# A change to a kernel

A Trainium2 kernel in raw Bass. Each change is traced through the code before it is run; then its result is given, and at the end why.

## The inputs

From the reference program:

~~~python
D_MODEL = 1024
BATCH = 1
SEQ = 256
DEPTH = 2
GRID_W = 64
CTX_LEN = 256
N_MIXERS = 2
N_A_LAYERS = (DEPTH + 1) // 2
N_B_LAYERS = DEPTH // 2
D_FF = 2816
N_MOD = 9
EPS = 1e-6
ROPE_BASE = 10000.0
Q_BLOCK = 128
NEG_INF = -1e30
A_HEADS = 8
A_HEAD_DIM = 64
A_V_DIM = 2 * A_HEAD_DIM
A_QKV_COLS = 3 * A_HEADS * A_V_DIM
A_WIDTH = A_HEADS * A_V_DIM
B_Q_HEADS = 16
B_KV_HEADS = 4
B_HEAD_DIM = 64
B_GROUP = B_Q_HEADS // B_KV_HEADS
B_QKV_COLS = (B_Q_HEADS + 2 * B_KV_HEADS) * B_HEAD_DIM
B_WIDTH = B_Q_HEADS * B_HEAD_DIM
WINDOW = 128
BAND_BLOCK = 128
HEAD_DIM = 64
NORM_EPS = 1e-6
RWKV_HEADS = 8
RWKV_WIDTH = RWKV_HEADS * HEAD_DIM
RWKV_DECAY_RANK = 64
RWKV_ICLR_RANK = 64
RWKV_GATE_RANK = 128
RWKV_GN_EPS = 64e-5
NSA_Q_HEADS = 8
NSA_KV_GROUPS = 2
NSA_CMP_LEN = 32
NSA_CMP_STRIDE = 16
NSA_CMP_HIDDEN = 256
NSA_SEL_BLOCK = 64
NSA_SEL_TOPN = 16
NSA_WINDOW = 512
NSA_FORCE_SCORE = 1e9
SWA_Q_HEADS = 8
SWA_KV_HEADS = 2
SWA_WINDOW = 128
REL_BUCKETS = 32
PEER_HEADS = 8
def setup_inputs(seed=0):
    out = dict(first_inputs(seed))
    for name, value in second_inputs(seed + 1).items():
        if name != "x":
            out[name + "_2"] = value
    return out
def setup_inputs(seed=0):
    import zlib
    import numpy as np
    out = dict(_drawn_inputs(seed))
    spreads = {}
    factors = {'b_q_gain': 6.371,
     'b_k_gain': 6.087,
     'b_sink': 8.0,
     'ln2_w_2': 3.203,
     'lnf_w_2': 2.844,
     'rwkv_k_k_2': 4.841,
     'rwkv_ln_w_2': 4.67,
     'rwkv_ln_b_2': 4.17,
     'nsa_pe_k_2': 7.796,
     'swa_sinks_2': 7.122}
    for name, (base, spread) in spreads.items():
        noise = np.random.default_rng([zlib.crc32(name.encode()), seed]).standard_normal(out[name].shape)
        drawn = base * np.exp(spread * noise) if base else spread * noise
        out[name] = __import__('jax').numpy.asarray(drawn.astype(out[name].dtype))
    for name, factor in factors.items():
        out[name] = (out[name] * factor).astype(out[name].dtype)
    return out
~~~

## The kernel

This version passes the check below. Parts that the changes do not touch are left out, as marked.

~~~python
import math
from contextlib import ExitStack
import numpy as np
import concourse.bass as bass
from concourse import mybir
P = 128
F32 = mybir.dt.float32
F32R = mybir.dt.float32r
U32 = mybir.dt.uint32
I32 = mybir.dt.int32
ALU = mybir.AluOpType
ACT = mybir.ActivationFunctionType
AX = mybir.AxisListType.X
D = 1024
DC = D // P
LAT, CTX = 256, 256
TOK = LAT + CTX
# ... lines 18 to 21 left out
HD = 64
# ... lines 23 to 29 left out
RC = RW // P
CH = 64
GN_EPS = 64e-5
DECAY = -math.exp(-0.5)
N_CMP, CMP_LEN, CMP_STRIDE = 15, 32, 16
# ... lines 35 to 47 left out
IN = dict(rw=0, nq=1792, nkc=2304, nvc=2432, nks=2560, nvs=2688, nkw=2816, nvw=2944, ngate=3072,
# ... lines 49 to 51 left out
def weight_plan():
    plan = []
    def add(name, layer, row, col, width=1):
        if len(plan) % W_TILE + width > W_TILE:
            while len(plan) % W_TILE:
                plan.append(None)
        plan.append((name, layer, row, col, width))
        plan.extend(["+"] * (width - 1))
# ... lines 60 to 77 left out
    def square(name, layer, cols, rows=D, abreast=1):
        for k in range(rows // P):
            for c in cols[:abreast]:
                add(name, layer, k * P, c)
        for c in cols[abreast:]:
            for k in range(rows // P):
                add(name, layer, k * P, c)
    ffn("pre", 0)
    align()
    square("a_w_qkv", 0, range(0, 2 * D, P), abreast=2)
    for half in range(2):
        for k in range(DC):
            add("a_w_qkv", 0, k * P, 2 * D + half * 512, 4)
    align()
    square("a_w_o", 0, range(0, D, P), abreast=4)
# ... lines 93 to 95 left out
    square("b_w_qkv", 0, range(0, D + 256, P), abreast=2)
    for k in range(DC):
        add("b_w_qkv", 0, k * P, D + 256, 2)
    align()
    square("b_w_o", 0, range(0, D, P), abreast=4)
    ffn("post", 1)
    align()
    for l in range(2):
        for n in MIX_ORDER:
            square("w_in", l, [n * P])
# ... lines 106 to 120 stand in the diff
        align()
        for m in range(DC):
            for i, name in enumerate(("w_br_a", "w_br_b", "w_br_c")):
                if i:
                    square("w_in", l, [IN["gates"] + i * D + m * P])
                square(name, l, [m * P], RW)
        square("w_out", l, range(0, D, P))
        for i in range(2 * PEER_H):
            square("peer_wq", l, [i * P])
# ... lines 130 to 155 left out
CONST_AT, N_CONST = columns([
# ... lines 157 to 166 left out
def constants():
# ... lines 168 to 186 left out
    pos = np.stack([t // 64, t % 64]).astype(np.float32)
# ... lines 188 to 204 left out
    fold = np.zeros((4, 2, N_CMP + 1, 2, N_CMP), np.float32)
# ... lines 206 to 219 left out
    def __init__(self, sem, unit=1):
        self.sem, self.unit, self.seen = sem, unit, {}
    def due(self, eng, n=1):
        self.seen[id(eng)] = self.seen.get(id(eng), 0) + n
        return self.unit * self.seen[id(eng)]
class Ring:
    def __init__(self, full, free, bufs):
        self.full, self.free, self.bufs = full, free, bufs
        self.claimed, self.taken = 0, 0
    def given_back(self, n=1):
        return max(self.claimed + n - len(self.bufs), 0)
    def filled(self, n=1):
        return self.taken + n
    def coming(self):
        return self.bufs[self.claimed % len(self.bufs)]
    def claim(self):
        self.claimed += 1
        return self.bufs[(self.claimed - 1) % len(self.bufs)]
    def take(self):
        self.taken += 1
        return self.bufs[(self.taken - 1) % len(self.bufs)]
def model_kernel(nc, wstream, adastream, cond, vecs, consts, onehots, tokens, peer_uv, out):
    ctx = ExitStack()
    with ctx:
        def sem(name):
            return ctx.enter_context(nc.semaphore(name))
        def sb(name, shape, dt=F32):
            return ctx.enter_context(nc.sbuf_tensor(name, shape, dt))
        def signal(name, unit=1):
            return Signal(sem(name), unit)
        def ring(name, bufs):
            return Ring(sem(name + "_full"), sem(name + "_free"), bufs)
        xT = sb("xT", [P, DC, TOK])
        hT = sb("hT", [P, DC, TOK])
# ... lines 254 to 262 left out
        with ExitStack() as split:
            def part(name, *shape):
                return split.enter_context(nc.sbuf_tensor(name, [P, *shape], F32R))
# ... lines 266 to 276 left out
        ps = ctx.enter_context(nc.psum_tensor("ps", [P, 8, 512], F32))
        def const(name, i=0, w=None):
            at, width = CONST_AT[name]
            w = w or width
            return cst[:, at + i * w:at + (i + 1) * w]
        def v(name, i=0, w=1):
            at = VEC_AT[name][0] + i
            return vec[:, at:at + w]
# ... lines 285 to 318 left out
        D_ = ring("psd", [ps[:, i, :] for i in range(4)])
        A_ = ring("psa", [ps[:, 4 + i, :] for i in range(4)])
# ... lines 321 to 336 left out
        class Weights:
            def __init__(self, pe):
                self.pe, self.at, self.owed, self.tile = pe, 0, 0, None
            def next(self, *key, width=1):
                while PLAN[self.at] in (None, "+"):
                    self.at += 1
                assert PLAN[self.at] == (*key, width), (PLAN[self.at], key, width)
                tile, b = divmod(self.at, W_TILE)
                if self.tile != tile:
                    self.pe.wait_ge(w_full[tile % W_SLOTS], 16 * (tile // W_SLOTS + 1))
                    if self.tile is not None:
                        self.owed += 1
                    self.tile = tile
                self.at += 1
                return wt[:, tile % W_SLOTS, b * P:(b + width) * P]
# ... lines 352 to 356 left out
        def make_mm(pe, W):
            def mm(o, lhsT, rhs, start=True, stop=True, inc=None, **kw):
                ins = pe.matmul(o, lhsT, rhs, start=start, stop=stop, **kw)
                if inc is not None:
                    ins.then_inc(inc, 1)
                elif W.owed and not start:
                    ins.then_inc(w_free, 1)
                    W.owed -= 1
                return ins
            return mm
        def pe_project(pe, W, mm, name, l, cols, T, ring_of, src, parts_ready=False):
# ... lines 368 to 385 left out
        def dve_part(dve, step, k, T, sq=hT, total=None):
# ... lines 387 to 399 left out
        def pe_parts(pe, mm, T, idle=0):
# ... lines 401 to 420 left out
        def act_squares(act, step, T):
            load_ln_exp(act)
            for k in range(DC):
                act.activation(hT[:, k, 0:T], xT[:, k, 0:T], ACT.Square).then_inc(sq_ready.sem, 1)
# ... lines 425 to 436 left out
        def dve_residual(dve, step, m, l, which, T, last, nxt=None):
# ... lines 438 to 467 left out
        def groups_of(name, layer, cols, col=0):
# ... lines 469 to 473 left out
        class SplitHi:
# ... lines 475 to 478 left out
            def ahead(self):
                if self.left:
# ... lines 481 to 484 left out
                    self.act.activation(hi, raw_group(g), ACT.Copy).then_inc(w_hi_ready.sem, 1)
# ... lines 486 to 504 left out
        class SplitWeights:
            def __init__(self, pe, W):
                self.pe, self.W, self.group, self.owed = pe, W, None, 0
            def next(self, *key, width=1):
                W = self.W
                while PLAN[W.at] in (None, "+"):
                    W.at += 1
                assert PLAN[W.at] == (*key, width), (PLAN[W.at], key)
                group, b = divmod(W.at, GROUP)
                if self.group != group:
                    self.pe.wait_ge(split_ring.full, split_ring.filled())
                    self.bufs = split_ring.take()
                    if self.group is not None:
                        self.owed += 1
                    self.group = group
                W.at += 1
                return [w[:, b * P:(b + width) * P] for w in self.bufs]
            def mm(self, o, pairs, start, stop, inc):
                for i, (a, b) in enumerate(pairs):
                    ins = self.pe.matmul(o, a, b, start=start and i == 0, stop=stop and i == len(pairs) - 1)
                if inc is not None:
                    ins.then_inc(inc, 1)
                elif self.owed and not start:
                    ins.then_inc(split_ring.free, 1)
                    self.owed -= 1
# ... lines 530 to 539 left out
        def pe_by_chunk(pe, SW, columns, T, key, before=lambda k: None):
# ... lines 541 to 560 left out
        def pe_split_project(pe, SW, name, cols, T, r, abreast=0, before=lambda k: None):
# ... lines 562 to 616 left out
        def dve_xn(dve, k, T):
            dve.tensor_tensor(hT[:, k, 0:T], xT[:, k, 0:T], rstd[:, 0:T], ALU.mult).then_inc(xn_ready.sem, 1)
# ... lines 619 to 634 left out
        def act_first_norm(act, step, groups, T):
            act_squares(act, step, T)
            weights = SplitHi(act, groups, 0, BEGUN)
            for k in range(DC):
# ... lines 639 to 641 left out
                act.activation(h_hi[:, k, 0:T], hT[:, k, 0:T], ACT.Copy).then_inc(h_hi_ready.sem, 1)
# ... lines 643 to 657 left out
        def dve_split_norm(dve, step, groups, l, sub, T, abreast=False):
            weights = SplitLo(dve, step, groups, BEGUN, BEGUN)
            dve.wait_ge(rstd_ready.sem, rstd_ready.due(dve))
            for k in range(DC + 2):
                if k < DC:
                    if k == DC - 1:
                        dve_scaled(dve, step, k, T, l, sub)
                    dve.tensor_tensor(hT[:, k, 0:T], hT[:, k, 0:T], rstd[:, 0:T], ALU.mult).then_inc(xn_ready.sem, 1)
# ... lines 666 to 683 left out
        def pe_ffn(pe, W, mm, which, l, T, idle=0, first=False):
# ... lines 685 to 713 left out
        def act_ffn(act, step, which, l, sub, T, following, first=False):
# ... lines 715 to 727 left out
            def hidden(j):
                act.wait_ge(raw_ready.sem, raw_ready.due(act))
                act.activation(hid_hi[:, j, 0:T], hid_raw[:, 0:T], ACT.Copy).then_inc(hid_hi_ready.sem, 1)
# ... lines 731 to 749 left out
        def dve_ffn(dve, step, which, l, sub, T, following, ada=(), nxt=None, first=False):
# ... lines 751 to 793 left out
        def pe_heads(pe, SW, mm, name, cols):
            n = len(cols)
            for i in range(n + 2):
# ... lines 797 to 805 left out
                if i >= 2:
# ... lines 807 to 809 left out
                    mm(D_.claim()[:, 0:LAT], const("rot"), qn).then_inc(D_.full, 1)
        def act_heads(act, step, n, weights):
            for i in range(n + 1):
                if i < n:
# ... lines 814 to 818 left out
                    act.activation(raw, bank, ACT.Copy).then_inc(raw_ring.full, 1)
# ... lines 820 to 859 left out
        def pe_a_qkv(pe, W, mm):
            SW = SplitWeights(pe, W)
            pe_heads(pe, SW, mm, "a_w_qkv", range(0, 2 * D, P))
            for half in range(2):
                pe.wait_ge(D_.free, D_.given_back(4))
                banks = [D_.claim() for _ in range(4)]
# ... lines 866 to 876 left out
        def dve_a_qkv(dve, step):
# ... lines 878 to 881 left out
            for half in range(2):
                for _ in range(DC // 2):
                    weights.ahead()
                for t in range(4):
                    dve.wait_ge(D_.full, D_.filled())
                    bank = D_.take()
                    dve.tensor_copy(vA[:, t, half * 512:(half + 1) * 512], bank).then_inc(D_.free, 1)
# ... lines 889 to 917 left out
        SA, SB, SN = Attention("a"), Attention("b"), Attention("n")
        def keys_of(q):
            return (0, TOK) if q < QT else (LAT, TOK)
        def pe_a_attend(pe, W, mm):
            n = len(A_UNITS)
            for i in range(n + LAG + 1):
                if i < n:
# ... lines 925 to 929 left out
                    for c in range(2):
                        r = slice(c * HD, (c + 1) * HD)
                        mm(s[:, c, 0:k1 - k0], qT[r, h, q * P:(q + 1) * P], kT[r, h, k0:k1],
                           inc=SA.scored if c else None)
# ... lines 934 to 953 left out
        def act_a_attend(act):
            n = len(A_UNITS)
            for i in range(n + LAG):
                if i >= LAG:
# ... lines 958 to 961 left out
                    act.activation(turned[u % 4][:, 0:w // P, :],
                                   turn_banks[u % 2][:, 0:w].rearrange("p (a b) -> p a b", b=P),
                                   ACT.Copy).then_inc(SA.kept, 1)
# ... lines 965 to 1017 left out
        def act_a_out(act, step):
            load_ln_exp(act)
            weights = SplitHi(act, with_next(groups_of("a_w_o", 0, D), ffn_groups("post", 0)), ahead=1)
            for h in range(A_HEADS + 2):
# ... lines 1022 to 1034 left out
                if h >= 2:
                    act.wait_ge(raw_ready.sem, raw_ready.due(act))
                    act.activation(h_hi[:, h - 2, :], oT[:, h - 2, :], ACT.Copy).then_inc(h_hi_ready.sem, 1)
# ... lines 1038 to 1080 left out
        def pe_b_qkv(pe, W, mm):
# ... lines 1082 to 1084 left out
            banks = [D_.claim() for _ in range(4)]
# ... lines 1086 to 1092 left out
            for g in range(B_KV):
                pe.wait_ge(D_.free, D_.given_back())
                r = slice(g % 2 * HD, (g % 2 + 1) * HD)
                mm(D_.claim(), const("sel", g % 2, P)[r, :], kB[r, g // 2, :]).then_inc(D_.full, 1)
# ... lines 1097 to 1147 left out
        def act_b_attend(act):
            n = len(B_PAIRS)
            for i in range(n + LAG):
                if i >= LAG:
                    u = i - LAG
                    act.wait_ge(SB.turned, u + 1)
                    act.activation(b_turned[u % 3], ps[:, 4:6].rearrange("p x (a b) -> p x a b", b=P),
                                   ACT.Copy).then_inc(SB.kept, 1)
# ... lines 1156 to 1232 left out
        def copy_out(dve, dst, w):
            dve.wait_ge(D_.full, D_.filled())
            bank = D_.take()
            dve.tensor_copy(dst, bank[:, 0:w]).then_inc(D_.free, 1)
# ... lines 1237 to 1254 left out
        ROWS = [slice(i * CH, (i + 1) * CH) for i in range(2)]
# ... lines 1256 to 1260 left out
        mix_ready = signal("mix_ready")
        level_ready, turned_ready = signal("level_ready"), signal("turned_ready")
        act_ready = signal("act_ready")
        to_act = signal("to_act")
# ... lines 1265 to 1267 left out
        def pe_rwkv_in(pe, W, mm, l):
            def project(n):
                pe_project(pe, W, mm, "w_in", l, [n * P], LAT, lambda _: D_, hT, parts_ready=n == MIX_ORDER[0])
# ... lines 1271 to 1277 left out
            pe.wait_ge(act_ready.sem, act_ready.due(pe))
# ... lines 1279 to 1284 left out
            pe.wait_ge(mix_ready.sem, mix_ready.due(pe))
# ... lines 1286 to 1290 left out
            pe.wait_ge(mix_ready.sem, mix_ready.due(pe))
# ... lines 1292 to 1294 left out
        def act_rwkv_in(act, step, l):
            act.wait_ge(to_act.sem, to_act.due(act))
            step(act.activation(zs[0:64, 12, :], zs[0:64, 12, :], ACT.Tanh))
            step(act.activation(zs[:, 13, :], zs[:, 13, :], ACT.Sigmoid))
            act.sem_inc(act_ready.sem, 1)
            for m in range(RC):
                for dst, bias in ((ld, "w0"), (iclr, "a0")):
                    act.wait_ge(A_.full, A_.filled())
                    bank = A_.take()
                    act.activation(dst[:, m], bank[:, 0:LAT], ACT.Sigmoid, bias=v(bias, l * RC + m)).then_inc(A_.free, 1)
            for m in range(RC):
                act.wait_ge(A_.full, A_.filled())
                bank = A_.take()
                act.activation(gate[:, m], bank[:, 0:LAT], ACT.Copy).then_inc(A_.free, 1)
            act.drain().then_inc(to_dve.sem, 1)
            load_ln_exp(act)
            act.wait_ge(to_act.sem, to_act.due(act))
# ... lines 1312 to 1321 left out
            act.wait_ge(to_act.sem, to_act.due(act))
            act_rsqrt(act, step, lcum, lcum, 1.0, 0.0)
            act.sem_inc(to_dve.sem, 1)
        def dve_rwkv_in(dve, step, l):
# ... lines 1326 to 1341 left out
            dve.sem_inc(to_act.sem, 1)
# ... lines 1343 to 1346 left out
            dve.sem_inc(mix_ready.sem, 1)
# ... lines 1348 to 1353 left out
            dve.sem_inc(to_act.sem, 1)
# ... lines 1355 to 1361 left out
            dve.sem_inc(to_act.sem, 1)
# ... lines 1363 to 1366 left out
            dve.sem_inc(mix_ready.sem, 1)
# ... lines 1368 to 1382 left out
        def pe_rwkv_core(pe, W, mm, l):
            def gram(a, b, t):
                pe.wait_ge(D_.free, D_.given_back(2))
                banks = [D_.claim() for _ in range(2)]
                for u in range(4):
                    for c in range(2):
                        x = slice(t * P + c * CH, t * P + (c + 1) * CH)
                        for g, r in enumerate(ROWS):
                            mm(banks[g][ROWS[c], u * CH:(u + 1) * CH], a[r, u, x], b[r, u, x],
                               inc=D_.full if u == 3 and c else None)
# ... lines 1393 to 1409 left out
            def turn(t, g):
                pe.wait_ge(mix_ready.sem, mix_ready.due(pe))
# ... lines 1412 to 1414 left out
            for level in range(1, LEVELS):
# ... lines 1416 to 1422 left out
                for t, g in CHAINS:
                    pe.wait_ge(act_ready.sem, act_ready.due(pe))
# ... lines 1425 to 1428 left out
            for t in range(2):
                for g in range(2):
                    pe.wait_ge(mix_ready.sem, mix_ready.due(pe))
                    by_rows(A_, LAK[t][g], lambda u, c, r: vtok[r, t, (2 * u + g) * HD:(2 * u + g + 1) * HD])
                pe.wait_ge(A_.free, A_.given_back(2))
                banks = [A_.claim() for _ in range(2)]
                for u in range(4):
                    for g in range(2):
                        f = slice((2 * u + g) * HD, (2 * u + g + 1) * HD)
                        for c, r in enumerate(ROWS):
                            mm(banks[c][ROWS[g], u * CH:(u + 1) * CH], atok[r, t, f], XT[t][g][r, u, :],
                               inc=A_.full if u == 3 and g else None)
            for t, g in CHAINS:
                pe.wait_ge(act_ready.sem, act_ready.due(pe))
                by_rows(A_, XT[t][g], lambda u, c, r: W1[t][g][r, u, :])
        def act_rwkv_core(act, step, l):
            for dst in (vtok, atok, btok, ktok):
                for t in range(2):
                    act.wait_ge(A_.full, A_.filled())
                    bank = A_.take()
                    act.activation(dst[:, t], bank, ACT.Copy).then_inc(A_.free, 1)
# ... lines 1450 to 1464 left out
            for t in range(2):
                for g in range(2):
                    rows_out(W1[t][g], act_ready)
                for c in range(2):
                    act.wait_ge(A_.full, A_.filled())
                    bank = A_.take()
                    act.activation(xat[:, :, t, c * CH:(c + 1) * CH],
                                   bank[:, 0:4 * CH].rearrange("p (u j) -> p u j", j=CH), ACT.Copy).then_inc(A_.free, 1)
            for t, g in CHAINS:
                rows_out(by_group(utok, t)[:, :, g, :])
        def dve_rwkv_core(dve, step, l):
# ... lines 1476 to 1500 left out
            for t in range(2):
                for g in range(2):
# ... lines 1503 to 1505 left out
                    dve.sem_inc(mix_ready.sem, 1)
                    level_of(t, g, 1)
                    dve.sem_inc(level_ready.sem, 1)
            for level in range(1, LEVELS):
# ... lines 1510 to 1517 left out
                for t, g in CHAINS:
                    added(XT[t][g])
                    dve.sem_inc(mix_ready.sem, 1)
# ... lines 1521 to 1524 left out
        N_ = ring("nsa_p", [ps[:, 6], ps[:, 7]])
        NSA_COLS = [*range(IN["nq"], IN["nvs"], P), IN["nkw"]]
# ... lines 1527 to 1529 left out
        def pe_rwkv_out(pe, W, mm, l):
            place = [0, None]
            def project(steps):
                for _ in range(steps):
                    n, k = divmod(place[0], DC)
                    place[0] += 1
                    if k == 0:
                        pe.wait_ge(N_.free, N_.given_back())
                        place[1] = N_.claim()
                    mm(place[1][:, 0:LAT], W.next("w_in", l, k * P, NSA_COLS[n]), hT[:, k, 0:LAT], k == 0, k == DC - 1,
                       N_.full if k == DC - 1 else None)
            for c in range(LAT // CH):
                t, r = c // 2, ROWS[c % 2]
                if c:
                    pe.wait_ge(mix_ready.sem, mix_ready.due(pe))
                    pe.wait_ge(D_.free, D_.given_back(2))
                    banks = [D_.claim() for _ in range(2)]
                    for u in range(4):
                        for g, q in enumerate(ROWS):
                            mm(banks[g][r, u * HD:(u + 1) * HD], xat[q, u, t, r], state[c - 1][q, u, :],
                               inc=D_.full if u == 3 else None)
                    project(CHAIN_STEPS)
                if c < LAT // CH - 1:
                    if c:
                        pe.wait_ge(mix_ready.sem, mix_ready.due(pe))
# ... lines 1555 to 1563 left out
            pe.wait_ge(mix_ready.sem, mix_ready.due(pe))
            banks = y_banks_of[l] = []
            for m in range(RC):
                pe.wait_ge(D_.free, D_.given_back())
                bank = D_.claim()
                banks.append(bank)
                for t in range(2):
                    for i, (a, b) in enumerate(((vtok, lrk), (utok, lrb))):
                        for hh, q in enumerate(ROWS):
                            h = 2 * m + hh
                            mm(bank[q, t * P:(t + 1) * P], a[:, t, h * HD:(h + 1) * HD], b[:, t, h, :], i == 0, False)
                    for c in range(max(2 * t, 1), 2 * t + 2):
                        for hh, q in enumerate(ROWS):
# ... lines 1577 to 1579 left out
            project(4)
            for m in range(RC):
                pe.wait_ge(mix_ready.sem, mix_ready.due(pe))
                mm(banks[m][:, LAT:2 * LAT], const("centre"), y_[:, m], inc=centred.sem)
            project(6)
            for m in range(RC):
                pe.wait_ge(act_ready.sem, act_ready.due(pe))
                pe.wait_ge(gn_ring.free, gn_ring.given_back())
# ... lines 1588 to 1594 stand in the diff
        def dve_rwkv_out(dve, step, l):
            def projected(n):
                dve.wait_ge(N_.full, N_.filled())
                bank = N_.take()[:, 0:LAT]
                if n < RC:
                    dve.tensor_scalar(fN[:, n, :], bank, SCALE, None, ALU.mult).then_inc(N_.free, 1)
                else:
                    dve.tensor_copy(fN[:, n, :], bank).then_inc(N_.free, 1)
            for c in range(LAT // CH):
                t, r = c // 2, ROWS[c % 2]
                if c:
                    for g in range(2):
# ... lines 1607 to 1609 left out
                        step(dve.tensor_tensor(o, o, bank[r, 0:256].rearrange("p (u f) -> p u f", f=HD), ALU.add))
                        dve.sem_inc(D_.free, 1)
                    dve.sem_inc(mix_ready.sem, 1)
                if c < LAT // CH - 1:
# ... lines 1614 to 1624 left out
                    dve.sem_inc(mix_ready.sem, 1)
                    if c:
                        projected(c - 1)
            projected(2)
            for m in range(RC):
                dve.wait_ge(D_.full, D_.filled())
                step(dve.tensor_copy(y_[:, m], D_.take()[:, 0:LAT]))
                dve.sem_inc(mix_ready.sem, 1)
            projected(3)
            for m in range(RC):
                dve.wait_ge(to_dve.sem, to_dve.due(dve))
                step(dve.scalar_tensor_tensor(out=y_[:, m], in0=y_banks_of[l][m][:, LAT:2 * LAT],
                                              scalar=v("ln_w", l * RC + m), in1=rstd_y[:, m], op0=ALU.mult, op1=ALU.mult))
                dve.sem_inc(D_.free, 1)
# ... lines 1639 to 1645 stand in the diff
                act.wait_ge(centred.sem, centred.due(act))
                step(act.activation(sqk_y[:, m], y_banks_of[l][m][:, LAT:2 * LAT], ACT.Square))
                act.sem_inc(act_ready.sem, 1)
            for m in range(RC):
                act.wait_ge(gn_ring.full, gn_ring.filled())
                bank = gn_ring.take()
                act_rsqrt(act, step, rstd_y[:, m], bank[:, 0:LAT], 1.0 / HD, const("gn_eps"))
                act.sem_inc(gn_ring.free, 1)
                act.sem_inc(to_dve.sem, 1)
        Q_ = Carve(B0)
        fN = ada_t[:, :, :].rearrange("p a b -> p (a b)").rearrange("p (m t) -> p m t", t=LAT)
        dup = Q_(4, 2, LAT)
        vsw = Q_(2, 3, P)
        ngate = Q_(2, 24)
        zpe = Q_(2, 16, 2, N_CMP + 1)
        hidc = Q_(2, 2, 30)
        hid_parts = Q_(2, 2 * P)
        kcmp = Q_(30)
        vcmp = Q_(2, HD)
        sc = Q_(8, N_CMP)
        pcT = Q_(QT, 8, P)
        mx8 = Q_(8)
        fS = Q_(5, LAT)
        dupS = Q_(2, LAT)
        vS = Q_(2, P)
        n_scores, n_probs, n_even = ([Q_(2, 2, LAT) for _ in range(3)] for _ in range(3))
# ... lines 1672 to 1779 stand in the diff
                for u in range(4):
                    for half, r in enumerate(ROWS):
                        mm(banks[half][:, u * N_CMP:(u + 1) * N_CMP], fN[r, u, q * P:(q + 1) * P],
                           kcmp[r, (u // 2) * N_CMP:(u // 2 + 1) * N_CMP], inc=D_.full if u == 3 else None)
                pe_project(pe, W, mm, "w_in", l, [IN["sq"] + (2 * q + i) * P for i in range(2)], LAT, lambda _: D_, hT)
                pe.wait_ge(mix_ready.sem, mix_ready.due(pe))
                for half in range(2):
                    pe.wait_ge(A_.free, A_.given_back())
                    bank = A_.claim()
                    for u in range(4):
                        ins = pe.transpose(bank[0:N_CMP, u * P:(u + 1) * P], sc[:, 4 * half + u, :], ident)
                    ins.then_inc(A_.full, 1)
            pe_project(pe, W, mm, "w_in", l, [IN["sk"]], LAT, lambda _: D_, hT)
            pe.wait_ge(D_.free, D_.given_back(2))
            banks = [D_.claim() for _ in range(2)]
            for k in range(DC):
                w = W.next("w_in", l, k * P, IN["sv"])
                for t in range(2):
                    mm(banks[t][:, 0:P], hT[:, k, t * P:(t + 1) * P], w, k == 0, k == DC - 1,
                       D_.full if k == DC - 1 else None)
            pe.wait_ge(mix_ready.sem, mix_ready.due(pe))
            for g in range(2):
                pe.wait_ge(D_.free, D_.given_back())
                mm(D_.claim()[:, 0:LAT], const("sel", g, P)[ROWS[g], :], fS[ROWS[g], 4, :]).then_inc(D_.full, 1)
        def act_nsa_cmp(act, step):
            for q in range(QT):
                act.wait_ge(to_act.sem, to_act.due(act))
# ... lines 1807 to 1815 left out
        def dve_cmp_swa(dve, step):
            def wide(a):
                return a.unsqueeze(2).to_broadcast([P, 8, N_CMP])
# ... lines 1819 to 1821 left out
            for q in range(QT):
                mask = const("cmp", q, N_CMP).unsqueeze(1).to_broadcast([P, 4, N_CMP])
                for half in range(2):
                    dve.wait_ge(D_.full, D_.filled())
                    bank = D_.take()
                    step(dve.scalar_tensor_tensor(out=sc[:, half::2, :],
                                                  in0=bank[:, 0:4 * N_CMP].rearrange("p (a b) -> p a b", b=N_CMP),
                                                  scalar=1.0, in1=mask, op0=ALU.mult, op1=ALU.add))
                    dve.sem_inc(D_.free, 1)
                step(dve.tensor_reduce(mx8, sc, AX, ALU.max))
                step(dve.tensor_scalar(mx8, mx8, NEG / 10, None, ALU.max))
                step(dve.tensor_tensor(sc, sc, wide(mx8), ALU.subtract))
                dve.sem_inc(to_act.sem, 1)
                scaled_out(fS[:, 2 * q, :])
                dve.wait_ge(to_dve.sem, to_dve.due(dve))
# ... lines 1837 to 1842 stand in the diff
                scaled_out(fS[:, 2 * q + 1, :])
                dve.wait_ge(to_dve.sem, to_dve.due(dve))
            copy_out(dve, fS[:, 4, :], LAT)
            for t in range(2):
                copy_out(dve, vS[:, t, :], P)
            dve.drain().then_inc(mix_ready.sem, 1)
            for g in range(2):
                copy_out(dve, dupS[:, g, :], LAT)
        N_PAIRS = [(kind, u, q) for u in range(4) for q in range(QT) for kind in ("nsa", "swa")]
        PARTS = dict(nsa=2, swa=1)
        n_banks = [ps[:, 0:2], ps[:, 2:4]]
        n_values = ps[:, 6]
        F_ = ring("gate_a", [ps[:, 7]])
# ... lines 1856 to 1862 left out
        def pe_rel(pe, W, mm, l):
# ... lines 1864 to 1880 left out
            for i in range(n + LAG + 1):
# ... lines 1882 to 1905 left out
                if i > LAG:
                    w = i - LAG - 1
                    kind, u, q = N_PAIRS[w]
                    values, cmp = values_in[kind], kind == "nsa"
# ... lines 1910 to 1925 left out
        def act_rel(act, l):
            n = len(N_PAIRS)
            base = l * n
            for i in range(n + LAG):
                if i >= LAG:
# ... lines 1931 to 1934 left out
                    act.activation(n_turned[w % 3][:, :, 0:nb, :],
                                   ps[:, 4:6, 0:nb * P].rearrange("p x (a b) -> p x a b", b=P),
                                   ACT.Copy).then_inc(SN.kept, 1)
                if i < n and i % 2:
                    act.wait_ge(F_.full, F_.filled())
                    act.activation(gate_a[:, i // 2, :], F_.take()[:, 0:LAT], ACT.Copy).then_inc(F_.free, 1)
# ... lines 1941 to 2068 left out
        def act_merge(act, step, l):
            weights = SplitHi(act, merge_groups(l), ahead=1)
            for n, (whole, hi, _) in enumerate(TO_SPLIT):
                act.activation(hi, whole, ACT.Copy).then_inc(h_hi_ready.sem, 1)
                if n in (3, 7, 11):
                    weights.ahead()
            for n in range(N_MERGE + 1):
# ... lines 2076 to 2087 left out
                if n and n % 3 == 0:
                    m = n // 3 - 1
                    act.wait_ge(raw_ready.sem, raw_ready.due(act))
                    act.activation(merged_hi[:, m], merged[:, m], ACT.Copy).then_inc(h_hi_ready.sem, 1)
# ... lines 2092 to 2210 left out
        def act_peer_squares(act, t):
            for half in range(2):
                seg = slice(4 * half, 4 * half + 4), slice(t * P, (t + 1) * P)
                act.wait_ge(res_ready.sem, res_ready.due(act))
                act.activation(hT[:, seg[0], seg[1]], xT[:, seg[0], seg[1]], ACT.Square).then_inc(part_ready.sem, 1)
# ... lines 2216 to 2273 left out
        def act_peer(act, step, l):
# ... lines 2275 to 2289 left out
            for i, (t, h) in enumerate(HEADS):
# ... lines 2291 to 2296 left out
                for s in range(h * PEER_K, (h + 1) * PEER_K):
# ... lines 2298 to 2303 left out
                    act.activation(diag[n % DIAGS], ident, ACT.Copy, scale=a[:, 1:2]).then_inc(diag_ready.sem, 1)
# ... lines 2305 to 2371 left out
        def dve_peer(dve, step, l, base):
# ... lines 2373 to 2377 left out
            for i, (t, h) in enumerate(HEADS):
# ... lines 2379 to 2384 left out
                for s in range(h * PEER_K, (h + 1) * PEER_K):
# ... lines 2386 to 2389 left out
                    n += 1
                    if s % PEER_K:
                        next(coming, None)
                assert next(coming, None) is None
                if (t, h) == (1, 1):
                    dve_peer_out(dve, step, 0, base + SLOTS)
            dve_peer_out(dve, step, 1, base + N_SLOTS)
        block = ctx.enter_context(nc.Block())
# ... lines 2398 to 2404 stand in the diff
            W = Weights(pe)
            mm = make_mm(pe, W)
            def b_out():
                pe_bias(pe, mm)
                SW = SplitWeights(pe, W)
                pe.wait_ge(D_.free, D_.given_back())
                keep_on(pe, D_.coming(), 4)
# ... lines 2412 to 2446 left out
        def _(act):
            step = Stepper(act, act_chain)
            def b_out():
                load_ln_exp(act)
                weights = SplitHi(act, with_next(groups_of("b_w_o", 0, D), ffn_groups("post", 1)), ahead=1)
                for k in range(DC):
                    act.activation(h_hi[:, k, 0:LAT], oB[:, k, :], ACT.Copy).then_inc(h_hi_ready.sem, 1)
# ... lines 2454 to 2561 left out
        def _(sp):
# ... lines 2563 to 2569 left out
            sp.wait_ge(phase_done, 4 * max(phases.values()))
            sp.dma_start(out, hT[:, :, 0:LAT]).then_inc(out_done.sem, 16)
            sp.wait_ge(out_done.sem, 16)
def pack(inputs):
# ... lines 2574 to 2611 left out
    for n, e in enumerate(PLAN):
        if isinstance(e, tuple):
            name, l, r, c, width = e
# ... lines 2615 to 2638 left out
~~~

## The check

Each version is built for the chip and then run in the instruction-level simulator with its race detector on. The run must end, and the outputs must be finite and agree with the reference within bounds. A version can fail by a data race, a semaphore race, a deadlock, NaN or inf, wrong values, a read of memory that it has not written, or a refusal by the build. The simulator fills memory that was never written with NaN and refuses most reads of bytes that still belong to an earlier tile. The race detector takes semaphore waits and drains, with what follows from them, as order. Queue order serves between TensorE's matmuls and transposes, except in the row-tile case below; on another engine it does not order a compute instruction's write after an earlier compute instruction's read, whatever the distance. It also counts as data races, when nothing orders them, two engines on one PSUM bank and 32-partition quadrant, reads included; two matmuls from different row tiles of one tiling mode into one bank and quadrant; and two Pool instructions in which different Q7 cores both read or both write the same 16 partitions, the cores being counted from each operand's start partition. A wait on an engine's compute instruction covers its earlier compute instructions. Most reads of SBUF or PSUM bytes last written under another tensor's name are refused, padding included.

## Change 1, to the kernel above

~~~diff
--- before.py
+++ after.py
@@ -106,15 +106,14 @@
             if n in AFTER_MIX:
                 add(AFTER_MIX[n], l, 0, 0, 4)
         square("w_in", l, [*range(IN["nq"], IN["nvs"], P), IN["nkw"]])
-        for c, width in ((IN["nvs"], 1), (IN["nvw"], 2)):
-            for k in range(DC):
-                add("w_in", l, k * P, c, width)
+        square("w_in", l, [IN["nvs"]])
         for name in ("nsa_ck", "nsa_cv"):
             for k in range(16):
                 add(name + "_w1", l, k * P, 0, 2)
-        for name in ("nsa_ck", "nsa_cv"):
-            for k in range(2):
-                add(name + "_w2", l, k * P, 0)
+        square("nsa_ck_w2", l, [0], 2 * P)
+        for k in range(DC):
+            add("w_in", l, k * P, IN["nvw"], 2)
+        square("nsa_cv_w2", l, [0], 2 * P)
         square("w_in", l, range(IN["sq"], IN["sv"], P))
         square("w_in", l, [IN["sv"]])
         square("w_in", l, range(IN["gates"], IN["gates"] + D, P))
@@ -1588,7 +1587,9 @@
                 mm(gn_ring.claim()[:, 0:LAT], bones, sqk_y[:, m]).then_inc(gn_ring.full, 1)
                 if m:
                     project(3)
-            project(21)
+            project(13)
+            pe_doubled(pe, mm, l, (0, 1))
+            project(8)
             assert place[0] == len(NSA_COLS) * DC
         sqk_y = fm(8 + 1)
         rstd_y = fm(3)
@@ -1639,7 +1640,10 @@
                 step(dve.scalar_tensor_tensor(out=y_[:, m], in0=y_[:, m], scalar=v("ln_b", l * RC + m), in1=bonus[:, m],
                                               op0=ALU.add, op1=ALU.add))
                 step(dve.tensor_tensor(oa[:, m], y_[:, m], gate[:, m], ALU.mult))
-                projected(RC + m)
+                if m < RC - 1:
+                    projected(RC + m)
+            dve_offsets(dve, step, l, 0)
+            projected(2 * RC - 1)
         def act_rwkv_out(act, step, l):
             load_ln_exp(act)
             for m in range(RC):
@@ -1672,108 +1676,122 @@
         n_turned = [Q_(2, 4, P) for _ in range(3)]
         st2 = Q_(8, 4, 4)
         swa_neg = Q_(8)
+        kcmp_ready = signal("kcmp_ready")
+        ngate_ready = signal("ngate_ready")
+        K_ = ring("nsa_k", [ps[:, 4 + i, :] for i in range(3)])
+        def pe_doubled(pe, mm, l, cols):
+            for i in cols:
+                pe.wait_ge(N_.free, l * len(NSA_COLS) + RC + i + 1)
+                for g in range(2):
+                    pe.wait_ge(D_.free, D_.given_back())
+                    r = ROWS[g]
+                    mm(D_.claim()[:, 0:LAT], const("sel", g, P)[r, :], fN[r, RC + i, :]).then_inc(D_.full, 1)
         def pe_nsa_in(pe, W, mm, l):
-            def doubled(cols):
-                for i in cols:
-                    for g in range(2):
-                        pe.wait_ge(D_.free, D_.given_back())
-                        r = ROWS[g]
-                        mm(D_.claim()[:, 0:LAT], const("sel", g, P)[r, :], fN[r, 4 + i, :]).then_inc(D_.full, 1)
-            doubled((0, 1))
-            for c, width in ((IN["nvs"], 1), (IN["nvw"], 2)):
-                pe.wait_ge(D_.free, D_.given_back(2))
-                banks = [D_.claim() for _ in range(2)]
-                for k in range(DC):
+            def compress(n, name):
+                pe.wait_ge(mix_ready.sem, mix_ready.due(pe))
+                pe.wait_ge(K_.free, K_.given_back())
+                bank = K_.claim()
+                for k in range(16):
+                    r = slice(k % 4 * 32, k % 4 * 32 + 32)
+                    mm(bank[r, 0:2 * P], zpe[:, n, k].rearrange("p g c -> p (g c)"),
+                       W.next(name + "_w1", l, k * P, 0, width=2), k < 4, k >= 12, K_.full if k == 15 else None)
+            def folded(n):
+                pe.wait_ge(act_ready.sem, act_ready.due(pe))
+                pe.wait_ge(K_.free, K_.given_back())
+                bank = K_.claim()
+                for h in range(2):
+                    mm(bank[:, h * 30:(h + 1) * 30], hid_parts[:, n, h * P:(h + 1) * P], const("fold"),
+                       inc=K_.full if h else None)
+            def values(banks, c, width, ks, full):
+                for k in ks:
                     w = W.next("w_in", l, k * P, c, width=width)
                     for t in range(2):
                         mm(banks[t][:, 0:width * P], hT[:, k, t * P:(t + 1) * P], w, k == 0, k == DC - 1,
-                           D_.full if k == DC - 1 else None)
-            doubled((2, 3))
-            for n, name in enumerate(("nsa_ck", "nsa_cv")):
-                pe.wait_ge(mix_ready.sem, mix_ready.due(pe))
-                pe.wait_ge(A_.free, A_.given_back())
-                bank = A_.claim()
-                for k in range(16):
-                    r = slice(k % 4 * 32, k % 4 * 32 + 32)
-                    mm(bank[r, 0:2 * P], zpe[:, n, k].rearrange("p g c -> p (g c)"),
-                       W.next(name + "_w1", l, k * P, 0, width=2), k < 4, k >= 12, A_.full if k == 15 else None)
-            for n, name in enumerate(("nsa_ck", "nsa_cv")):
-                pe.wait_ge(act_ready.sem, act_ready.due(pe))
-                pe.wait_ge(A_.free, A_.given_back())
-                bank = A_.claim()
-                for h in range(2):
-                    mm(bank[:, h * 30:(h + 1) * 30], hid_parts[:, n, h * P:(h + 1) * P], const("fold"),
-                       inc=A_.full if h else None)
-            for n, name in enumerate(("nsa_ck", "nsa_cv")):
-                pe.wait_ge(act_ready.sem, act_ready.due(pe))
-                if n == 0:
-                    pe.wait_ge(D_.free, D_.given_back())
-                    bank = D_.claim()
-                    for k in range(2):
-                        w = W.next(name + "_w2", l, k * P, 0)
-                        for half in range(2):
-                            mm(bank[half * HD:(half + 1) * HD, 0:30], w[:, 0:HD], hidc[:, n, k, :], k == 0, k == 1,
-                               D_.full if k and half else None)
-                else:
-                    pe.wait_ge(D_.free, D_.given_back(2))
-                    banks = [D_.claim() for _ in range(2)]
-                    for k in range(2):
-                        w = W.next(name + "_w2", l, k * P, 0)
-                        for g in range(2):
-                            mm(banks[g][0:N_CMP, 0:HD], hidc[:, n, k, g * N_CMP:(g + 1) * N_CMP], w[:, 0:HD],
-                               k == 0, k == 1, D_.full if k else None)
+                           full if k == DC - 1 else None)
+            pe.wait_ge(K_.free, K_.given_back(2))
+            values([K_.claim() for _ in range(2)], IN["nvs"], 1, range(DC), K_.full)
+            compress(0, "nsa_ck")
+            pe_doubled(pe, mm, l, (2,))
+            folded(0)
+            compress(1, "nsa_cv")
+            pe.wait_ge(act_ready.sem, act_ready.due(pe))
+            pe.wait_ge(D_.free, D_.given_back())
+            bank = D_.claim()
+            for k in range(2):
+                w = W.next("nsa_ck_w2", l, k * P, 0)
+                for half in range(2):
+                    mm(bank[half * HD:(half + 1) * HD, 0:30], w[:, 0:HD], hidc[:, 0, k, :], k == 0, k == 1,
+                       D_.full if k and half else None)
+            pe_doubled(pe, mm, l, (3,))
+            pe.wait_ge(D_.free, D_.given_back(2))
+            banks = [D_.claim() for _ in range(2)]
+            values(banks, IN["nvw"], 2, range(2), None)
+            folded(1)
+            values(banks, IN["nvw"], 2, range(2, DC), D_.full)
+            pe.wait_ge(act_ready.sem, act_ready.due(pe))
+            pe.wait_ge(D_.free, D_.given_back(2))
+            banks = [D_.claim() for _ in range(2)]
+            for k in range(2):
+                w = W.next("nsa_cv_w2", l, k * P, 0)
+                for g in range(2):
+                    mm(banks[g][0:N_CMP, 0:HD], hidc[:, 1, k, g * N_CMP:(g + 1) * N_CMP], w[:, 0:HD],
+                       k == 0, k == 1, D_.full if k else None)
         def act_nsa_in(act, step, l):
+            act.preload_act_table_set("gelu_and_others")
+            for t in range(2):
+                act.wait_ge(K_.full, K_.filled())
+                act.activation(vsw[:, t, 0, :], K_.take()[:, 0:P], ACT.Copy).then_inc(K_.free, 1)
+            for n in range(2):
+                act.wait_ge(K_.full, K_.filled())
+                bank = K_.take()
+                step(act.activation(hid_parts[:, n, :], bank[:, 0:2 * P], ACT.Copy))
+                act.sem_inc(K_.free, 1)
+                act.sem_inc(act_ready.sem, 1)
+                act.wait_ge(K_.full, K_.filled())
+                bank = K_.take()
+                step(act.activation(hidc[:, n, :, :].rearrange("p h c -> p (h c)"), bank[:, 0:60], ACT.Gelu))
+                act.sem_inc(K_.free, 1)
+                act.sem_inc(act_ready.sem, 1)
+            act.preload_act_table_set("sigmoid_and_others")
             act.wait_ge(to_act.sem, to_act.due(act))
-            step(act.activation(ngate, vsw[:, :, 2, 0:24], ACT.Sigmoid))
-            act.preload_act_table_set("gelu_and_others")
-            for n in range(2):
-                act.wait_ge(A_.full, A_.filled())
-                bank = A_.take()
-                step(act.activation(hid_parts[:, n, :], bank[:, 0:2 * P], ACT.Copy))
-                act.sem_inc(A_.free, 1)
-                act.sem_inc(act_ready.sem, 1)
-            for n in range(2):
-                act.wait_ge(A_.full, A_.filled())
-                bank = A_.take()
-                step(act.activation(hidc[:, n, :, :].rearrange("p h c -> p (h c)"), bank[:, 0:60], ACT.Gelu))
-                act.sem_inc(A_.free, 1)
-                act.sem_inc(act_ready.sem, 1)
+            act.activation(ngate, vsw[:, :, 2, 0:24], ACT.Sigmoid).then_inc(ngate_ready.sem, 1)
+        def dve_offsets(dve, step, l, n):
+            if n == 0:
+                step(dve.memset(zpe.rearrange("p a b c d -> p (a b c) d")[:, :, N_CMP:], 0.0))
+            dve.wait_ge(D_.full, D_.filled(2))
+            banks = [D_.take()[:, 0:LAT].rearrange("p (c l x) -> p c l x", l=8, x=2) for _ in range(2)]
+            for par in range(2):
+                r = slice(par * HD, (par + 1) * HD)
+                for a in range(2):
+                    pos = v(("pe_k", "pe_v")[n], l * 16 + a * 8, 8)[r, :]
+                    for g in range(2):
+                        o = zpe[r, n, a * 8:(a + 1) * 8, g, 0:N_CMP].rearrange("p l c -> p c l")
+                        ins = dve.tensor_tensor(o, banks[g][r, a:a + N_CMP, :, par],
+                                                pos.unsqueeze(1).to_broadcast([HD, N_CMP, 8]), ALU.add)
+            step(ins)
+            dve.sem_inc(D_.free, 2)
+            dve.sem_inc(mix_ready.sem, 1)
         def dve_nsa_in(dve, step, l):
-            def doubled(cols):
-                for i in cols:
-                    for g in range(2):
-                        dve.wait_ge(D_.full, D_.filled())
-                        bank = D_.take()
-                        step(dve.tensor_copy(dup[:, i, g, :], bank[:, 0:LAT]))
-                        dve.sem_inc(D_.free, 1)
-            pads = zpe.rearrange("p a b c d -> p (a b c) d")[:, :, N_CMP:]
-            step(dve.memset(pads, 0.0))
-            doubled((0, 1))
-            for n, name in enumerate(("pe_k", "pe_v")):
-                for par in range(2):
-                    r = slice(par * HD, (par + 1) * HD)
-                    tokens16 = dup[r, n].rearrange("p g (c l x) -> p g c l x", l=8, x=2)
-                    for a in range(2):
-                        pos = v(name, l * 16 + a * 8, 8)[r, :]
-                        for g in range(2):
-                            o = zpe[r, n, a * 8:(a + 1) * 8, g, 0:N_CMP].rearrange("p l c -> p c l")
-                            step(dve.tensor_tensor(o, tokens16[:, g, a:a + N_CMP, :, par],
-                                                   pos.unsqueeze(1).to_broadcast([HD, N_CMP, 8]), ALU.add))
-                dve.sem_inc(mix_ready.sem, 1)
-            for t in range(2):
-                copy_out(dve, vsw[:, t, 0, :], P)
+            def doubled(i):
+                for g in range(2):
+                    copy_out(dve, dup[:, i, g, :], LAT)
+            dve_offsets(dve, step, l, 1)
+            doubled(2)
+            dve.wait_ge(D_.full, D_.filled())
+            bank = D_.take()
+            step(dve.tensor_copy(kcmp, bank[:, 0:30]))
+            dve.sem_inc(D_.free, 1)
+            dve.sem_inc(kcmp_ready.sem, 1)
+            doubled(3)
             for t in range(2):
                 copy_out(dve, vsw[:, t, 1:3, :].rearrange("p a b -> p (a b)"), 2 * P)
             dve.drain().then_inc(to_act.sem, 1)
-            doubled((2, 3))
-            dve.wait_ge(D_.full, D_.filled())
-            bank = D_.take()
-            dve.tensor_copy(kcmp, bank[:, 0:30]).then_inc(D_.free, 1)
             for g in range(2):
                 dve.wait_ge(D_.full, D_.filled())
                 bank = D_.take()
                 dve.tensor_copy(vcmp[0:N_CMP, g, :], bank[0:N_CMP, 0:HD]).then_inc(D_.free, 1)
         def pe_cmp_swa(pe, W, mm, l):
+            pe.wait_ge(kcmp_ready.sem, kcmp_ready.due(pe))
             for q in range(QT):
                 pe.wait_ge(D_.free, D_.given_back(2))
                 banks = [D_.claim() for _ in range(2)]
@@ -1837,6 +1855,8 @@
                 step(dve.tensor_reduce(mx8, sc, AX, ALU.add))
                 step(dve.tensor_scalar(mx8, mx8, 1e-30, None, ALU.max))
                 step(dve.reciprocal(mx8, mx8))
+                if q == 0:
+                    dve.wait_ge(ngate_ready.sem, ngate_ready.due(dve))
                 step(dve.tensor_tensor(mx8, mx8, ngate[:, q].rearrange("p (h i) -> p h i", i=3)[:, :, 0], ALU.mult))
                 step(dve.tensor_tensor(sc, sc, wide(mx8), ALU.mult))
                 dve.sem_inc(mix_ready.sem, 1)
@@ -2398,7 +2418,7 @@
         GATHER_STAGE = 17
         SPLIT_STAGES = (1, 3, 4, 5, 6, 8, 9, 16, 24)
         N_STAGES = 10 + 2 * 8 + 1
-        RUN_ON = (0, 3, 4)
+        RUN_ON = (0, 3, 4, 12, 13, 20, 21)
         out_done = signal("out_done", 16)
         @block.tensor
         def _(pe):
~~~

### Trace

1. The hunks, in order:
- `weight_plan`: nvs, then ck_w1 and cv_w1, then ck_w2, nvw (width 2) and cv_w2.
- `pe_rwkv_out`: `project(21)` becomes 13, `pe_doubled(0, 1)`, 8. This touches D_ (banks 0-3) and N_ (banks 6, 7).
- `dve_rwkv_out`: `projected(7)` moves behind `dve_offsets(..., 0)`, which writes zpe.
- New names: `kcmp_ready`, `ngate_ready`, ring `K_` on banks 4, 5, 6.
- `pe_nsa_in`, `act_nsa_in`, `dve_nsa_in` rewritten; A_ is no longer used there. ACT now writes vsw part 0, and zpe is made straight from PSUM.
- `pe_cmp_swa` waits `kcmp_ready`; `dve_cmp_swa` waits `ngate_ready` at q = 0.
- `RUN_ON` gains 12, 13, 20, 21.

2. Weight order. PE takes nvs 8, ck_w1 16 (width 2), cv_w1 16, ck_w2 2, nvw k = 0, 1, then `folded(1)` (no weights), nvw 2..7, cv_w2 2. `square("nsa_ck_w2", l, [0], 2 * P)` gives rows 0 and 128, the keys asked for. The assert in `next` holds.

3. `project` counts. `NSA_COLS` has 7 + 1 = 8 columns, so 64 steps. 4 + 6 + 9 + 21 = 40 leaves 24 for the six `project(CHAIN_STEPS)` calls. Before `pe_doubled`, 24 + 4 + 6 + 9 + 13 = 56 steps have run: columns 0..6 complete. The last 8 are column 7, and the assert holds.

4. Deadlock between `pe_doubled` and DVE? i = 0 waits N_.free >= 8l + 5, which is `projected(4)` after DVE's m = 0; i = 1 waits 8l + 6, after m = 1. The four D_ claims reuse the four y banks, freed at m = 0..3. DVE's m needs `to_dve`, which ACT gives after gn m, and all gn matmuls precede `project(13)`. `projected(6)` needs column 6, complete at step 56. `dve_offsets(0)` needs two D_.full, from i = 0. Column 7's N_ claim needs 6 frees, reached after m = 1. `projected(7)` comes after the offsets and needs only `project(8)`. No cycle.

5. D_ in stage 13. PE claims: i=0,1 (4), i=2 (2), ck_w2 (1), i=3 (2), nvw (2), cv_w2 (2), 13 in all. DVE takes: offsets 2 + 2, `doubled(2)` 2, kcmp 1, `doubled(3)` 2, nvw 2, vcmp 2. Same order. The nvw claim needs 7 frees beyond the stage's own start: 4 + 2 + 1 = 7, all ahead of DVE's wait on `doubled(3)`. The cv_w2 claim needs 9, given by `doubled(3)`. The total was 15 and is now 13, so the ring starts elsewhere next time; the printed claims ask for banks by ring only. Whether a left-out line fixes a D_ position cannot be seen.

6. K_ ring. PE claims nvs on 4, 5; compress 0 on 6; folded 0 on 4; compress 1 on 5; folded 1 on 6. ACT takes vsw twice, then compress, folded, compress, folded: the same order. Free thresholds in layer 0 are 0, 0, 1, 2, 3, all earlier ACT frees. In layer 1 the first is 6 + 2 - 3 = 5 of 6 already given.

7. Does K_ meet other users of banks 4-6, whose semaphores it does not wait on? The gn ring's banks are left out; suppose 4 and 5. Its last reader is ACT's `act_rsqrt` for m = 3, followed by `to_dve`, then DVE's stepped operation, then D_.free, on which the fourth D_ claim in `pe_doubled` waits. PE reaches nvs after that, so the read is ordered. Bank 6 holds N_ column 6, read by `projected(6)` at m = 2, also before m = 3's D_.free. Bank 7 is not in K_. A_ readers of `act_rwkv_core` precede all of stage 12's ACT work.

8. After K_, `pe_cmp_swa` transposes into A_ banks 4-7. PE has waited on `act_ready` after Gelu 1, which follows every ACT read of K_. Bank 7's `projected(7)` precedes the mix_ready of offsets 1, on which compress 1 waits. A_ loses 4 claims and 4 takes per layer, so its position is unchanged. Closed.

9. act_ready and mix_ready. ACT gives hid 0, gelu 0, hid 1, gelu 1; PE waits in folded(0), before ck_w2, folded(1), before cv_w2. Matched. DVE gives offsets 0, offsets 1; PE waits in compress 0, 1. Matched.

10. `dve_offsets` operands. in0 is PSUM `banks[g][r, a:a+15, :, par]`, [64, 15, 8], with 256 = 16·8·2; pos is SBUF at the same start partition; output is zpe on r. There is only one PSUM tensor input, the limit the Trainium skill states for VectorE. The eight writes are disjoint and only the last is stepped, which covers the earlier ones. The pads for both n are memset once, at n = 0, before either compress reads.

11. RUN_ON. The added handshakes fit a meaning of "no barrier after stages 12 and 13" (rwkv_out to nsa_in, nsa_in to cmp_swa); the stage code itself is left out. What did those barriers cover?
- fN: `pe_doubled` waits N_.free per column; indices 4 + i match 8l + RC + i + 1.
- kcmp: stepped, then `kcmp_ready`; PE waits first thing in stage 14.
- ngate: `ngate_ready` before DVE's first read. Any later ACT read follows DVE's q = 1 `to_act`.
- vsw part 0, by ACT: PE's gelu wait covers it. Parts 1, 2 and vcmp, by DVE: the drain into mix_ready in `dve_cmp_swa` covers them for PE.
- ACT's read of `vsw[:, :, 2, 0:24]`: after the drain's `to_act`.

12. Carved reuse without the barrier. zpe sits at floats 2864..3888 of B0, perhaps over rstd_y = `fm(3)`. DVE writes it after its stepped reads, and ACT's writes there are ordered by `to_dve`. PE's centre and gn reads have been consumed. Ordered.

13. vsw is the harder one: ACT writes it as soon as nvs lands. The PE chain behind that goes back to D_.free of m = 3, which DVE gives before its last two operations, on `y_[:, 3]`, `bonus[:, 3]`, `gate[:, 3]` and `oa[:, 3]`. So those reads are unordered with ACT's writes. Do the bytes meet? vsw starts at 4·2·256 = 2048; part 0 is 2048..2176 for t = 0 and 2432..2560 for t = 1. If `fm(n)` is a slot of 4·256 = 1024 floats from B0, slot 2 begins at 2048 and its m = 3 chunk is 2816..3072. Part 0 falls in chunks m = 0 and m = 1, whose stepped uses precede D_.free of m = 3. No overlap at that layout. The definition of `fm` is left out, so some risk remains. hid_parts comes after compress 0, hence after offsets 0 and all of DVE's loop.

14. Split accumulation. nvw k = 0, 1, then `folded(1)`, then k = 2..7: folded writes K_ bank 6, nvw two D_ banks, so its `first_mm` clears other banks' bits only. `pe_doubled`'s two row tiles use separate D_ banks. ACT preloads the gelu set before Gelu and a sigmoid set before Sigmoid. Closed.

15. Weighing. Every count matches and each removed barrier has a replacement wait. The riskiest new access is ACT's `vsw[:, t, 0, :]` against DVE's m = 3 tail; the D_.free wait in `pe_doubled` together with the chunk positions closes it, subject to the unseen `fm`. The forecast is a pass, with a data race as the main alternative.

Verdict before the run: it passes the check (chance of passing: 75 in 100).

### Result

The version passed the check. It also gave the right result on a Trainium2 chip.

## Why change 1 passed

A near version failed with a data race:

~~~text
PsumBankConflict: PSUM bank conflict (core 0): DVE READ(ps) and the earlier PE WRITE(ps) both use PSUM bank 7, partitions 0-31, and nothing orders them: the earlier instruction is PE instruction #9359 and engine DVE is only synchronized with PE instructions through #9358.
Prior Instruction I-10880 :  PE Matmult wait:S[psa_free]>=229 out=[dt.float32@ps_set+3584:[[4096, 128], [1, 128]]] in=[dt.float32@wt_set+3072:[[6144, 128], [1, 128]], dt.float32@hT_set:[[4096, 128], [1, 128]]] start_tensor_calc=True stop_tensor_calc=False tile_size=(128, 128) tile_position=(0, 0) 
[cut]
~~~

From that version to this one:

~~~diff
--- before.py
+++ after.py
@@ -1679,4 +1679,5 @@
         kcmp_ready = signal("kcmp_ready")
         ngate_ready = signal("ngate_ready")
+        K_ = ring("nsa_k", [ps[:, 4 + i, :] for i in range(3)])
         def pe_doubled(pe, mm, l, cols):
             for i in cols:
@@ -1689,17 +1690,17 @@
             def compress(n, name):
                 pe.wait_ge(mix_ready.sem, mix_ready.due(pe))
-                pe.wait_ge(A_.free, A_.given_back())
-                bank = A_.claim()
+                pe.wait_ge(K_.free, K_.given_back())
+                bank = K_.claim()
                 for k in range(16):
                     r = slice(k % 4 * 32, k % 4 * 32 + 32)
                     mm(bank[r, 0:2 * P], zpe[:, n, k].rearrange("p g c -> p (g c)"),
-                       W.next(name + "_w1", l, k * P, 0, width=2), k < 4, k >= 12, A_.full if k == 15 else None)
+                       W.next(name + "_w1", l, k * P, 0, width=2), k < 4, k >= 12, K_.full if k == 15 else None)
             def folded(n):
                 pe.wait_ge(act_ready.sem, act_ready.due(pe))
-                pe.wait_ge(A_.free, A_.given_back())
-                bank = A_.claim()
+                pe.wait_ge(K_.free, K_.given_back())
+                bank = K_.claim()
                 for h in range(2):
                     mm(bank[:, h * 30:(h + 1) * 30], hid_parts[:, n, h * P:(h + 1) * P], const("fold"),
-                       inc=A_.full if h else None)
+                       inc=K_.full if h else None)
             def values(banks, c, width, ks, full):
                 for k in ks:
@@ -1708,6 +1709,6 @@
                         mm(banks[t][:, 0:width * P], hT[:, k, t * P:(t + 1) * P], w, k == 0, k == DC - 1,
                            full if k == DC - 1 else None)
-            pe.wait_ge(A_.free, A_.given_back(2))
-            values([A_.claim() for _ in range(2)], IN["nvs"], 1, range(DC), A_.full)
+            pe.wait_ge(K_.free, K_.given_back(2))
+            values([K_.claim() for _ in range(2)], IN["nvs"], 1, range(DC), K_.full)
             compress(0, "nsa_ck")
             pe_doubled(pe, mm, l, (2,))
@@ -1739,16 +1740,16 @@
             act.preload_act_table_set("gelu_and_others")
             for t in range(2):
-                act.wait_ge(A_.full, A_.filled())
-                act.activation(vsw[:, t, 0, :], A_.take()[:, 0:P], ACT.Copy).then_inc(A_.free, 1)
+                act.wait_ge(K_.full, K_.filled())
+                act.activation(vsw[:, t, 0, :], K_.take()[:, 0:P], ACT.Copy).then_inc(K_.free, 1)
             for n in range(2):
-                act.wait_ge(A_.full, A_.filled())
-                bank = A_.take()
+                act.wait_ge(K_.full, K_.filled())
+                bank = K_.take()
                 step(act.activation(hid_parts[:, n, :], bank[:, 0:2 * P], ACT.Copy))
-                act.sem_inc(A_.free, 1)
+                act.sem_inc(K_.free, 1)
                 act.sem_inc(act_ready.sem, 1)
-                act.wait_ge(A_.full, A_.filled())
-                bank = A_.take()
+                act.wait_ge(K_.full, K_.filled())
+                bank = K_.take()
                 step(act.activation(hidc[:, n, :, :].rearrange("p h c -> p (h c)"), bank[:, 0:60], ACT.Gelu))
-                act.sem_inc(A_.free, 1)
+                act.sem_inc(K_.free, 1)
                 act.sem_inc(act_ready.sem, 1)
             act.preload_act_table_set("sigmoid_and_others")
~~~

The near version broke on PSUM bank 7. `N_` is `ps[:, 6]` and `ps[:, 7]`; column 7 of `NSA_COLS` lands in bank 7, and DVE drains it last, in `projected(2 * RC - 1)`. PE goes from `project(8)` straight to the nvs projection, with no wait on that read.

The line that keeps it right is `K_ = ring("nsa_k", [ps[:, 4 + i, :] for i in range(3)])`: banks 4 to 6 only. In the near version nvs claimed two banks of `A_`, banks 4 to 7. The printed wait `psa_free>=229` is claimed + 2 - 4, so 231 claims preceded; 231 mod 4 is 3, which is bank 7. `ps_set+3584` is 7 × 512, and the 128-column `hT` operand fits the first nvs matmul. `psa_free` says nothing about `N_.free`. The printed part of the message gives no id for the DVE read; DVE being synchronized through #9358, the PE instruction just before the nvs matmul, fits `projected(7)`, which waits on `N_.full` of column 7.

The deciding rule, one bank and quadrant for two engines unordered, comes from the check and the message; the Trainium skill's PSUM page also calls such overlap a hardware collision.

Bank 7 returns through `A_` in `pe_cmp_swa`, after compress 1 has waited on the `mix_ready` that DVE gives behind `projected(7)`.

The trace in hindsight. The forecast was right. Step 7, "Bank 7 is not in K_", and step 8, which orders bank 7's later use behind `projected(7)`, closed the risk that the near version met. Recounted and correct: 40 + 24 = 64 project steps, 13 `D_` claims against 15, free thresholds 0, 0, 1, 2, 3, then 5. Step 15 ranked `vsw` as riskiest, while the near run broke on bank 7. Steps 7, 12 and 13 rest partly on left-out lines: the gn ring's banks and `fm`; step 11 rests on a guess about `RUN_ON`. The pass settles that no race arises there in the simulator; the assumed layouts stay unconfirmed.

To carry over. When work is moved ahead of another engine's last read of a PSUM bank, compute which bank each ring claim lands on from the running claim count, and check every other ring that names the same bank, since one ring's free semaphore covers another's readers only where those reads are ordered before that free.
